# A change to a kernel

A Trainium2 kernel in Tile for eight cores. Each change is traced through the code before it is run; then its result is given, and at the end why.

## The inputs

From the reference program:

~~~python
D_MODEL = 1024
BATCH = 1
SEQ = 256
DEPTH = 2
CHUNK = 64
Q_BLOCK = 128
EPS = 1e-6
A_HEADS = 8
A_NOPE = 64
A_ROPE = 32
A_VDIM = 64
A_QLORA = 256
A_KVLORA = 128
ROPE_THETA = 10000.0
B_HEADS = 4
B_DIM = 64
POOL_WINDOWS = (2, 4, 8, 16)
POOL_CH = 64
A_WIDTH = A_HEADS * A_VDIM
B_WIDTH = B_HEADS * B_DIM
C_WIDTH = len(POOL_WINDOWS) * POOL_CH
D_MIX = A_WIDTH + B_WIDTH + C_WIDTH
A_IN = A_QLORA + A_KVLORA + A_ROPE
B_IN = 3 * B_WIDTH
D_IN = A_IN + B_IN + C_WIDTH
N_GROUPS = 4
EXPERTS_PER_GROUP = 8
TOP_K_INNER = 2
D_EXPERT = 256
kernel_name = 'hybrid_mla_stickbreak_pool_hmoe'
_drawn_inputs = setup_float32
def setup_float32(seed: int = 0) -> dict:
    key = jax.random.key(0)
    ks = jax.random.split(key, 20)
    L, D = DEPTH, D_MODEL
    def nrm(k, shape, fan_in):
        return jax.random.normal(k, shape, jnp.float32) * (fan_in ** -0.5)
    def gain(k, shape):
        return 1.0 + 0.02 * jax.random.normal(k, shape, jnp.float32)
    return {
        'x': jax.random.normal(ks[0], (BATCH, SEQ, D), jnp.float32),
        'norm1_g': gain(ks[1], (L, D)),
        'w_in': nrm(ks[2], (L, D, D_IN), D),
        'q_norm_g': gain(ks[3], (L, A_QLORA)),
        'w_uq': nrm(ks[4], (L, A_QLORA, A_HEADS * (A_NOPE + A_ROPE)), A_QLORA),
        'kv_norm_g': gain(ks[5], (L, A_KVLORA)),
        'w_ukv': nrm(ks[6], (L, A_KVLORA, A_HEADS * (A_NOPE + A_VDIM)), A_KVLORA),
        'pool_w': nrm(ks[7], (L, len(POOL_WINDOWS), POOL_CH, POOL_CH), POOL_CH),
        'pool_scale': gain(ks[8], (L, C_WIDTH)),
        'w_out': nrm(ks[9], (L, D_MIX, D), D_MIX),
        'norm2_g': gain(ks[10], (L, D)),
        'w_group': nrm(ks[11], (L, D, N_GROUPS), D),
        'b_group': 0.01 * jax.random.normal(ks[12], (L, N_GROUPS), jnp.float32),
        'w_expert': nrm(ks[13], (L, D, N_GROUPS * EXPERTS_PER_GROUP), D),
        'b_expert': 0.01 * jax.random.normal(ks[14], (L, N_GROUPS * EXPERTS_PER_GROUP), jnp.float32),
        'w_gate': nrm(ks[15], (L, N_GROUPS, EXPERTS_PER_GROUP, D, D_EXPERT), D),
        'w_up': nrm(ks[16], (L, N_GROUPS, EXPERTS_PER_GROUP, D, D_EXPERT), D),
        'w_down': nrm(ks[17], (L, N_GROUPS, EXPERTS_PER_GROUP, D_EXPERT, D), D_EXPERT),
        'final_g': gain(ks[18], (D,)),
    }
def setup_float32(seed=0):
    import zlib
    import numpy as np
    out = dict(_drawn_inputs(seed))
    spreads = {}
    factors = {'q_norm_g': 8.0, 'kv_norm_g': 2.823, 'b_group': 3.026, 'final_g': 8.481, 'b_expert': 3.218}
    for name, (base, spread) in spreads.items():
        noise = np.random.default_rng([zlib.crc32(name.encode()), seed]).standard_normal(out[name].shape)
        drawn = base * np.exp(spread * noise) if base else spread * noise
        out[name] = __import__('jax').numpy.asarray(drawn.astype(out[name].dtype))
    for name, factor in factors.items():
        out[name] = (out[name] * factor).astype(out[name].dtype)
    return out
def setup_inputs():
    return {k: jnp.asarray(v).astype(jnp.bfloat16) for k, v in setup_float32(0).items()}
~~~

## The kernel

This version passes the check below. Parts that the changes do not touch are left out, as marked.

~~~python
import numpy as np
import concourse.bass as bass
from concourse import mybir
BF = mybir.dt.bfloat16
F16 = mybir.dt.float16
F32 = mybir.dt.float32
U16 = mybir.dt.uint16
ALU = mybir.AluOpType
ACT = mybir.ActivationFunctionType
AX = mybir.AxisListType
ALLC = ("core_a", "core_b", "hbm")
G8 = [list(range(8))]
# ... lines 13 to 28 left out
for _n, _w in (("ident", 128), ("nident", 128), ("ident_big", 128), ("mneg", 128), ("lneg", 128), ("neg8", 128),
               ("utri", 128), ("ones", 128), ("iota1", 32)):
# ... lines 31 to 33 left out
def _consts():
# ... lines 35 to 41 left out
    put("ident_big", BIG * (p == c))
    put("mneg", -BIG * (p >= c))
# ... lines 44 to 46 left out
    put("ones", 1.0)
# ... lines 48 to 50 left out
    for g, w in enumerate((2, 4, 8, 16)):
# ... lines 52 to 72 left out
def kernel(tc, ins, outs):
    nc = tc.nc
    a16, es_np, wm_np, f32_np, mk_np = _consts()
    cc_d = nc.inline_tensor(np.concatenate([a16.view(np.uint16), f32_np.view(np.uint16)], 1), name="cc")
# ... lines 77 to 80 left out
    idb_d = nc.inline_tensor(np.eye(128).astype(ml_dtypes.bfloat16), name="idb")
# ... lines 82 to 84 left out
    with tc.sbuf_pool(name="cst", bufs=1) as cp, tc.sbuf_pool(name="wk", bufs=1) as wk, tc.sbuf_pool(name="wp", bufs=6) as wp, \
            tc.psum_pool(name="psa", bufs=5) as ppa, tc.psum_pool(name="psb", bufs=3) as ppb, \
            tc.manual_schedule(engines={mybir.EngineType.PE, mybir.EngineType.Activation, mybir.EngineType.DVE, mybir.EngineType.SP}):
        def ps(shape=(128, 512), dt=F32):
            return ppa.tile(list(shape), dt, tag="psa", name="psa")
        def psB(shape=(128, 512), dt=F32):
# ... lines 91 to 96 stand in the diff
        c16 = cct[:, 0:C16_W].bitcast(F16)
        cf = cct[:, C16_W:C16_W + 520].bitcast(F32)
        es = cp.tile([32, 1024], F16, name="es")
# ... lines 100 to 115 stand in the diff
        epst = {}
        for key, v in (("1", EPS), ("k", EPS * EPS), ("q", 96 * EPS * EPS), ("1024", 1024 * EPS)):
            epst[key] = cp.tile([128, 1], F32, name=f"eps{key}")
            nc.gpsimd.memset(epst[key][:], v)
        def keep_warm(n, after=None):
            pw_ = psB()
# ... lines 122 to 131 stand in the diff
        wr = [cp.tile([128, 36], BF, name=f"wr{l}") for l in range(2)]
        wrf = [cp.tile([128, 36], F32, name=f"wrf{l}") for l in range(2)]
        pw = [cp.tile([64, 32], BF, name=f"pw{l}") for l in range(2)]
        bias = cp.tile([128, 2, 36], BF, name="bias")
        wgu = [[None] * 4 for l in range(2)]
        wd = [cp.tile([128, 4, 2, 1024], BF, name=f"wd{l}") for l in range(2)]
        gbc = cp.tile([128, 128], BF, name="gbc")
        wmt = cp.tile([128, 384], F16, name="wmt")
        qk = [cp.tile([98, 2, 256], (F32, F16)[l], name=f"qk{l}") for l in range(2)]
        bulk = []
        def bdma(o, i):
            d = nc.sync.dma_start(out=o, in_=i)
            n = len(bulk)
            if n >= 4:
                tc.add_manual_dep(d.ins, bulk[n - 4].name, SYNC, reason="bulk pacing")
            bulk.append(d.ins)
        def gate(n, behind):
# ... lines 149 to 159 stand in the diff
                         (wA[l][:, :, 512:576], w[:, :, bass.ds(hb * 64 + 672, 64)]),
                         (wA[l][:, :, 576:608], w[:, :, bass.ds(pid * 32 + 928, 32)]),
                         (wA[l][:, :, 608:672], w[:, :, bass.ds(hb * 64 + 1184, 64)])):
                if l == 0:
                    nc.sync.dma_start(out=a, in_=b)
                else:
                    bdma(a, b)
        def load_small(l, eng):
            eng.dma_start(out=wuq[l][:, :, 0:96], in_=ins["w_uq"][l].rearrange("(k p) c -> p k c", p=128))
            eng.dma_start(out=wukv[l][:], in_=ins["w_ukv"][l])
        def swaps(l):
            e = (nc.gpsimd, nc.vector)[l]
            e.tensor_copy(wA[l][:, :, 416:432], wA[l][:, :, 400:416])
            e.tensor_copy(wA[l][:, :, 432:448], wA[l][:, :, 384:400])
            e.tensor_copy(wuq[l][:, :, 96:112], wuq[l][:, :, 80:96])
            e.tensor_copy(wuq[l][:, :, 112:128], wuq[l][:, :, 64:80])
        def load_small2(l, eng, eng2):
            nc.sync.dma_start(out=pw[l][:], in_=ins["pool_w"][l, bass.ds(hb, 1), :, bass.ds((pid % 2) * 32, 32)].rearrange("a c d -> (a c) d"))
            o = ins["w_out"][l]
# ... lines 179 to 181 left out
            eng2.dma_start(out=wr[l][:, 0:32], in_=ins["w_expert"][l])
            eng2.dma_start(out=wr[l][:, 32:36], in_=ins["w_group"][l])
        def load_moe(l):
            for e in range(4):
                wgu[l][e] = wp.tile([128, 8, 512], BF, tag="wgu", name=f"wgu{l}{e}")
                for hh in range(2):
                    ks = slice(hh * 4, hh * 4 + 4)
                    bdma(wgu[l][e][:, ks, 0:256], ins["w_gate"][l, 0, e].rearrange("(k p) f -> p k f", p=128)[:, ks])
                    bdma(wgu[l][e][:, ks, 256:512], ins["w_up"][l, 0, e].rearrange("(k p) f -> p k f", p=128)[:, ks])
            for e in range(4):
                for f in range(2):
                    bdma(wd[l][:, e, f], ins["w_down"][l, 0, e, f * 128:f * 128 + 128, :])
        R_G2, R_GQ, R_GK, R_FIN, R_PS = 0, 16, 20, 22, 30
        pq_ = nc.gpsimd.dma_start
        pq_(out=rowsq[0:4, :], in_=ins["q_norm_g"].rearrange("l (k p) -> (l k) p", p=128))
        pq_(out=rowsq[4:6, :], in_=ins["kv_norm_g"].rearrange("l (k p) -> (l k) p", p=128))
        pq_(out=qk[0][96:98], in_=mk_d[:, :, :])
        pq_(out=rows2[0:16, :], in_=ins["norm2_g"].rearrange("l (k p) -> (l k) p", p=128))
        pq_(out=rows2[30:32, 0:32], in_=ins["pool_scale"][:, :])
# ... lines 201 to 204 left out
        nc.sync.dma_start(out=wmt[:], in_=wm_d[bass.ds(hb, 1)].rearrange("a p c -> (a p) c"))
        load_small2(0, nc.sync, nc.gpsimd)
        nc.sync.dma_start(out=xsl[:], in_=x[0, :, bass.ds(nc.sync.snap(pid * 128), 128)].rearrange("(t p) d -> p t d", p=128))
        pq_(out=bias[:, :, 0:32], in_=ins["b_expert"][:, :].unsqueeze(0).broadcast_to([128, 2, 32]))
        pq_(out=bias[:, :, 32:36], in_=ins["b_group"][:, :].unsqueeze(0).broadcast_to([128, 2, 4]))
# ... lines 210 to 215 left out
        nc.sync.dma_start(out=gbc[:], in_=ins["final_g"][bass.ds(nc.sync.snap(pid * 128), 128)].unsqueeze(0).broadcast_to([128, 128]))
        load_moe(1)
        def C(n, rows=128):
            return c16[0:rows, C16[n][0]:C16[n][1]]
        gp = ps((128, 1024), BF)
        nc.tensor.transpose(gp[:, 0:16], rows1[:], idb[0:16, 0:16])
        g1c = cp.tile([128, 16], F32, name="g1c")
        nc.vector.tensor_copy(g1c[:], gp[:, 0:16])
        def act(o, i, f, **kw):
            return nc.scalar.activation(o, i, f, **kw)
        def rsq(o, i, key, scale=1.0, n=128):
            act(o, i, ACT.Ln, bias=epst[key][0:n, :], scale=scale)
            return act(o, o, ACT.Exp, scale=-0.5)
        xg = cp.tile([128, 8, 256], F16, name="xg0")
        x_all = cp.tile([128, 8, 2, 128], F16, name="x_all")
# ... lines 231 to 252 stand in the diff
        gsl = cp.tile([128, 4], F32, name="gsl")
        def prep_gains():
            gp2 = psB((128, 1024), BF)
            nc.tensor.transpose(gp2[:, 0:32], rows2[:], idb[0:32, 0:32])
            nc.vector.tensor_copy(gcol[:], gp2[:, 0:32])
        def prep_late(l):
            if l == 0:
                nc.vector.tensor_scalar_mul(g2x[:], gcol[:, R_G2:R_G2 + 16], 32.0)
                nc.vector.tensor_copy(gsl[:, 0:1], g1c[:, bass.ds(pid_v + 8, 1)])
                nc.vector.tensor_copy(gsl[:, 1:2], gcol[:, bass.ds(pid_v + R_G2, 1)])
                nc.vector.tensor_copy(gsl[:, 2:3], gcol[:, bass.ds(pid_v + (R_G2 + 8), 1)])
            nc.vector.tensor_scalar(wrf[l][:], wr[l][:], gsl[:, 1 + l:2 + l], 32.0, ALU.mult, ALU.mult)
# ... lines 265 to 271 stand in the diff
        lg_all = cp.tile([128, 8, 74], F32, name="lg_all")
        rec = cp.tile([128, 8, 128], F16, name="rec")
        va = cp.tile([128, 2, 128], F16, name="va")
        nc.gpsimd.memset(va[:], 1.0)
        def gather(dst, src, pat, how="repeat"):
            with tc.collective(replica_groups=G8, shared_outs=[dst], sems=1) as cc:
                (recv,) = cc.sems
                inc = cc.remote_dma_broadcast_einops(dst, src, remote_sem=recv, **{how: pat})
                cc.wait_inc(recv, inc, acquire=[dst])
        ones1 = onesf[:, 0:1]
# ... lines 282 to 288 stand in the diff
            dge = wk.tile([128, 2, 128], BF, name="dge")
            dgef = dge[:].rearrange("p t c -> p (t c)")
            rbc = wk.tile([128, 256], F32, name="rbc")
            rt_tok = wk.tile([128, 2], F32, name="rt_tok")
            csr = wk.tile([64, 256], F32, name="csr")
            def norms():
                for t in range(2):
                    nc.vector.tensor_scalar_mul(dg[:, t, :], idb[:], ssq[:, t:t + 1])
                nc.gpsimd.tensor_copy(dge[:], dg[:])
                pr_ = psB()
                nc.tensor.matmul(pr_[:, 0:256], onesf[:], dg[:].rearrange("p t c -> p (t c)"), start=True, stop=True)
                rsq(rbc[:], pr_[:, 0:256], "1", scale=1.0 / 1024)
                nc.gpsimd.tensor_tensor(csr[:], cf[0:64, 0:256], rbc[0:64, :], ALU.mult)
                rsq(rt_tok[:], ssq[:], "1", scale=1.0 / 1024)
            def proj(c0, parts, p=None):
                p = ps() if p is None else p
                n = 8 * len(parts)
                i = 0
                for xx in parts:
                    for k in range(8):
# ... lines 309 to 386 stand in the diff
            nc.tensor.matmul(sc[:, 128:384], qTl[:, 128:256], kTl[:, 0:256], start=True, stop=True)
            sT = ps()
            nc.tensor.matmul(sT[:, 0:256], kTl[:, 0:128], qTl[:, 0:256], start=True, stop=False, skip_group_check=True)
            nc.tensor.matmul(sT[:, 256:384], kTl[:, 128:256], qTl[:, 128:256], start=False, stop=False, skip_group_check=True)
            ez = wk.tile([128, 384], F32, name="ez")
            lz = wk.tile([128, 384], F32, name="lz")
            sp = wk.tile([128, 384], F16, name="sp")
            az = wk.tile([128, 384], F16, name="az")
            act(ez[:], z[:, 0:384], ACT.Exp, scale=0.125)
            nc.vector.tensor_scalar_min(ez[:], ez[:], float(2.0 ** 60))
            act(lz[:], ez[:], ACT.Ln, bias=1.0)
            mx = wk.tile([128, 2], F32, name="mx")
            dgm = wk.tile([128, 2, 128], BF, name="dgm")
            for t in range(2):
                a, b = ((0, 128), (128, 384))[t]
# ... lines 402 to 429 stand in the diff
            nc.tensor.matmul(z[:, 128:256], C("neg8"), sp[:, 256:384], start=False, stop=True, skip_group_check=True)
            act(az[:], z[:, 0:384], ACT.Exp, scale=0.125)
            pd = psB()
            nc.tensor.matmul(pd[0:64, 0:256], vu[:, 0, 32:96], wmt[:, 0:256], start=True, stop=False)
            nc.tensor.matmul(pd[0:64, 128:256], vu[:, 1, 32:96], wmt[:, 256:384], start=False, stop=True)
            dT = wk.tile([64, 256], F16, name="dT")
            nc.vector.tensor_copy(dT[:], pd[0:64, 0:256])
            mixed = wk.tile([128, 256], F16, name="mixed")
            pya = ps()
            nc.tensor.matmul(pya[:, 0:256], va[:, 0, :], pT[:, 0:256], start=True, stop=False)
            nc.tensor.matmul(pya[:, 128:256], va[:, 1, :], pT[:, 256:384], start=False, stop=True)
            if l == 0:
                prep_gains()
            pyc = psB()
            nc.tensor.matmul(pyc[0:32, 0:256], pw[l][:], dT[:], start=True, stop=True)
            pyb = psB()
            nc.tensor.matmul(pyb[0:32, 0:256], vu[:, 0, 0:32], az[:, 0:256], start=True, stop=False)
            last = nc.tensor.matmul(pyb[0:32, 128:256], vu[:, 1, 0:32], az[:, 256:384], start=False, stop=True)
            keep_warm(8, last)
            den = wk.tile([64, 256], F32, name="den")
            act(den[:], pya[64:128, 0:256], ACT.Ln)
            act(den[:], den[:], ACT.Exp, scale=-1.0)
            nc.vector.tensor_tensor(mixed[0:64, :], pya[0:64, 0:256], den[:], ALU.mult)
            nc.vector.tensor_scalar_mul(mixed[96:128, :], pyc[0:32, 0:256], gcol[0:32, R_PS + l:R_PS + l + 1])
            nc.vector.tensor_copy(mixed[64:96, :], pyb[0:32, 0:256])
            gather(every[:], mixed[:], "R p f -> S p R f")
            if l == 0:
                tpx = ps((128, 1024), BF)
                for t in range(2):
                    nc.tensor.transpose(tpx[:, t * 128:t * 128 + 128], xsl[:, t, :], idb[:])
                nc.vector.tensor_copy(xres[0][:], tpx[:, 0:256])
                nc.scalar.copy(xr16[0][:], tpx[:, 0:256])
            prep_late(l)
            pT2 = ps()
# ... lines 464 to 468 left out
            nc.vector.tensor_tensor(xn[:], pT2[:, 0:256], xcur[:], ALU.add)
            sqx = wk.tile([128, 256], BF, name="sqx")
            act(sqx[:], xn[:], ACT.Square)
            plg = ps()
# ... lines 473 to 478 left out
            gather(lg_all[:], lgs[:], "R p f -> S p R f")
            pK = psB()
            for t in range(2):
                for r in range(8):
                    nc.tensor.matmul(pK[:, t * 128:t * 128 + 128], every[:, r, t * 128:t * 128 + 128], wo[l][:, r, :], start=(r == 0), stop=False)
                last = nc.tensor.matmul(pK[:, t * 128:t * 128 + 128], xr16[l][:, t * 128:t * 128 + 128], C("ident"), start=False, stop=True)
            keep_warm(14, last)
            xk = wk.tile([128, 2, 128], F16, name="xk")
            nc.scalar.copy(xk[:].rearrange("p t d -> p (t d)"), pK[:, 0:256])
            gather(x_all[:].rearrange("p r t d -> p r (t d)"), xk[:].rearrange("p t d -> p (t d)"), "R p f -> S p R f")
            ls = wk.tile([128, 2, 37], F32, name="ls")
            rt = wk.tile([128, 2], F32, name="rt")
            m = nc.vector.tensor_reduce(rt[:], lg_all[:, :, 36:74:37].rearrange("p r c -> p c r"), AX.X, ALU.add)
            if l == 0:
                gate(20, m)
            rsq(rt[:], rt[:], "1024")
            nc.vector.tensor_reduce(ls[:].rearrange("p t c -> p (t c)"), lg_all[:].rearrange("p r c -> p c r"), AX.X, ALU.add)
# ... lines 496 to 500 left out
            for t in range(2):
                nc.vector.scalar_tensor_tensor(lg[:, t, :], ls[:, t, 0:36], rt[:, t:t + 1], bias[:, l, :], ALU.mult, ALU.add)
            nc.vector.tensor_reduce(gm[:], lg[:, :, 32:36], AX.X, ALU.max)
            for t in range(2):
                nc.vector.tensor_scalar(pen[:, t, :], lg[:, t, 32:36], gm[:, t:t + 1], -1e30, ALU.is_lt, ALU.mult)
            nc.vector.tensor_tensor(elm[:].rearrange("p t (g e) -> p t g e", g=4), lg[:, :, 0:32].rearrange("p t (g e) -> p t g e", g=4),
                                    pen[:].unsqueeze(3).broadcast_to([128, 2, 4, 8]), ALU.add)
            for t in range(2):
                nc.vector.max(top[:, t, :], elm[:, t, :])
            sel = wk.tile([128, 2, 32], F16, name="sel")
            nc.vector.tensor_tensor(sel[:], elm[:], top[:, :, 1:2].broadcast_to([128, 2, 32]), ALU.is_ge)
# ... lines 512 to 514 left out
            nc.tensor.matmul(pc[:, 32:64], C("ones"), sel[:, 0, :], start=False, stop=True)
# ... lines 516 to 532 left out
            tl = nc.scalar.preload_act_table_set("silu_and_others")
            ts = wk.tile([128, 8, 128], F16, name="ts")
            for h in range(2):
# ... lines 536 to 542 left out
                if h == 0:
                    nc.vector.tensor_tensor(ts[:, 0:4, :], pg[:].rearrange("p (r s) -> p r s", r=4),
                                            gs4.unsqueeze(2).broadcast_to([128, 4, 128]), ALU.mult)
                else:
                    for rr in range(4):
                        act(ts[:, 4 + rr, :], pg[:, rr * 128:rr * 128 + 128], ACT.Copy, scale=gs4[:, rr:rr + 1])
            wsum = wk.tile([128, 2], F32, name="wsum")
            nc.vector.scalar_tensor_tensor(wsum[:], e2[:], 1.0, gs[:], ALU.add, ALU.mult)
            nc.vector.reciprocal(wsum[:], wsum[:])
            cmb = wk.tile([128, 2, 32], F32, name="cmb")
            for t in range(2):
                nc.vector.scalar_tensor_tensor(cmb[:, t, :], ee[:, t, :], wsum[:, t:t + 1], sel[:, t, :], ALU.mult, ALU.mult)
            slr = wk.tile([128, 2, 6], BF, name="slr")
            for t in range(2):
                nc.vector.tensor_copy(slr[:, t, 2:6], cmb[:, t, bass.ds(pid_v * 4, 4)])
            nc.vector.tensor_copy(slr[:, :, 0], rt[:])
            nc.vector.tensor_tensor(slr[:, :, 1], rt[:], slr[:, :, 0], ALU.subtract)
            psl = psB()
            for t in range(2):
                nc.tensor.matmul(psl[:, 0:6], P[:, t].rearrange("p e s -> p (e s)"), slr[:, t, :], start=(t == 0), stop=(t == 1))
            pgu = ps()
            for k in range(8):
                for e in range(4):
                    last_gu = nc.tensor.matmul(pgu[32 * e:32 * e + 32, :], ts[:, k, 32 * e:32 * e + 32], wgu[l][e][:, k, :], start=(k == 0), stop=(k == 7),
                                     tile_position=(0, 32 * e))
            rslot = wk.tile([128, 2], F32, name="rslot")
            nc.vector.tensor_copy(rslot[:, 1:2], psl[:, 0:1])
            nc.vector.tensor_tensor(rslot[:, 0:1], rslot[:, 1:2], psl[:, 1:2], ALU.add)
            cslot = wk.tile([128, 1], F32, name="cslot")
            for e in range(4):
                nc.vector.tensor_tensor(cslot[32 * e:32 * e + 32, :], rslot[32 * e:32 * e + 32, 0:1], psl[32 * e:32 * e + 32, 2 + e:3 + e], ALU.mult)
            pp2 = psB((128, 1024), F16)
            for t in range(2):
                tt = nc.tensor.transpose(pp2[0:32, t * 128:t * 128 + 128], pos[:, t, :], C("ident"))
            posT = wk.tile([32, 256], F16, name="posT")
            nc.vector.tensor_copy(posT[:], pp2[0:32, 0:256])
            sil = wk.tile([128, 256], F32, name="sil")
            si = act(sil[:], pgu[:, 0:256], ACT.Silu, scale=rslot[:, 0:1])
            tl = nc.scalar.preload_act_table_set("natural_log_exp_and_others")
            hid = wk.tile([128, 256], F16, name="hid")
            nc.vector.scalar_tensor_tensor(hid[:], pgu[:, 256:512], cslot[:], sil[:], ALU.mult, ALU.mult)
            def scat(r2, after=None):
                pb = psB()
                for rr in range(2):
                    r = 2 * r2 + rr
                    mm = nc.tensor.matmul(pb[:, rr * 256:rr * 256 + 256], es[:, r * 128:r * 128 + 128], posT[:], start=True, stop=True)
                nc.vector.tensor_scalar(PT[:, 2 * r2:2 * r2 + 2, :].rearrange("p r t -> p (r t)"), pb[:], cf[:, 256:257], None, ALU.is_equal)
            scat(0)
            ph = ps((128, 1024), F16)
            for f in range(2):
                nc.tensor.transpose(ph[:, f * 128:f * 128 + 128], hid[:, f * 128:f * 128 + 128], C("ident"))
            hT = wk.tile([128, 2, 128], F16, name="hT")
            nc.vector.tensor_copy(hT[:].rearrange("p f s -> p (f s)"), ph[:, 0:256])
            ysl = wk.tile([128, 8, 128], F16, name="ysl")
            for hh in range(2):
                py = ps()
                for f in range(2):
                    for e in range(4):
                        last_dn = nc.tensor.matmul(py[32 * e:32 * e + 32, :], hT[:, f, 32 * e:32 * e + 32], wd[l][:, e, f, hh * 512:hh * 512 + 512],
                                         start=(f == 0), stop=(f == 1), tile_position=(0, 32 * e))
# ... lines 603 to 605 left out
                else:
                    nc.scalar.copy(dst, py[:])
            gather(rec[:], ysl[:], "R p S f -> S p R f", how="rearrange")
            for r2 in range(1, 4):
                scat(r2, last_dn)
            keep_warm(4, last_dn)
            if l == 0:
                swaps(1)
            pay = wk.tile([128, 256], F16, name="pay")
            s2 = wk.tile([128, 2], F32, name="s2")
            pxx = ps()
            if l == 0:
                for r in range(8):
                    m = nc.tensor.matmul(pxx[:, 0:256], rec[:, r, :], PT[:, r, :], start=(r == 0), stop=(r == 7))
                    if r == 0:
                        gate(38, m)
# ... lines 622 to 628 stand in the diff
                for t in range(2):
# ... lines 630 to 636 stand in the diff
                    for r in range(8):
                        nc.tensor.matmul(pxx[:, t * 128:t * 128 + 128], PT[:, r, t * 128:t * 128 + 128], rec[:, r, :], start=(r == 0), stop=(r == 7))
                xf = wk.tile([128, 256], F32, name="xf")
                for t in range(2):
                    tsl = slice(t * 128, t * 128 + 128)
# ... lines 642 to 649 stand in the diff
                gate(41, m)
            hi = nxt[:]
        rf = wk.tile([128, 2], F32, name="rf")
        rsq(rf[:], ssq[:], "1", scale=1.0 / 1024)
        ob = xt
        for t in range(2):
            src = nxt[:, :, t * 128:t * 128 + 128]
            dst = ob[:, t, :].rearrange("p (r d) -> p r d", r=8)
            if t == 0:
                nc.vector.tensor_scalar_mul(dst, src, rf[:, t:t + 1])
            else:
                act(dst, src, ACT.Copy, scale=rf[:, t:t + 1])
            (nc.sync, nc.scalar)[t].dma_start(out=out[0, t * 128:t * 128 + 128, :], in_=ob[:, t, :])
~~~

## The check

Each version is built for the chip and then run in the instruction-level simulator with its race detector on. The run must end, and the outputs must be finite and agree with the reference within bounds. A version can fail by a data race, a semaphore race, a deadlock, NaN or inf, wrong values, a read of memory that it has not written, or a refusal by the build. The simulator fills memory that was never written with NaN and refuses most reads of bytes that still belong to an earlier tile. Tile gives a tile its slot at its first write; tiles of one tag take their slots in the order in which the code first writes them, while other ready work may be reordered; a deadlock over slots is found when the kernel is built. The race detector takes semaphore waits and drains, with what follows from them, as order. Queue order serves between TensorE's matmuls and transposes, except in the row-tile case below; on another engine it does not order a compute instruction's write after an earlier compute instruction's read, whatever the distance. It also counts as data races, when nothing orders them, two engines on one PSUM bank and 32-partition quadrant, reads included; two matmuls from different row tiles of one tiling mode into one bank and quadrant; and two Pool instructions in which different Q7 cores both read or both write the same 16 partitions, the cores being counted from each operand's start partition. A wait on an engine's compute instruction covers its earlier compute instructions. Most reads of SBUF or PSUM bytes last written under another tensor's name are refused, padding included.

## Change 1, to the kernel above

~~~diff
--- before.py
+++ after.py
@@ -91,6 +91,7 @@
             return ppb.tile(list(shape), dt, tag="psb", name="psb")
         x = ins["x"]
         xt = cp.tile([128, 2, 1024], BF, name="xt")
+        xo = cp.tile([32, 1024], BF, name="xo")
         xsl = cp.tile([128, 2, 128], BF, name="xsl")
         idb = cp.tile([128, 128], BF, name="idb")
         cct = cp.tile([128, C16_W + 520], U16, name="cct")
@@ -100,16 +101,25 @@
         rows1 = cp.tile([16, 128], BF, name="rows1")
         rows2 = cp.tile([32, 128], BF, name="rows2")
         rowsq = cp.tile([8, 128], BF, name="rowsq")
+        wA = [cp.tile([128, 8, 672], BF, name=f"wA{l}") for l in range(2)]
+        pid = nc.sync.partition_id()
+        nc.scalar.dma_start(out=idb[:], in_=idb_d[:, :])
+        nc.scalar.dma_start(out=rows1[:], in_=ins["norm1_g"].rearrange("l (k p) -> (l k) p", p=128))
+        nc.sync.dma_start(out=xo[:], in_=x[0, bass.ds(nc.sync.snap(pid * 32), 32), :])
+        w0 = ins["w_in"][0].rearrange("(k p) c -> p k c", p=128)
+        nc.sync.dma_start(out=wA[0][:, :, 256:416], in_=w0[:, :, 256:416])
+        nc.sync.dma_start(out=wA[0][:, :, 0:256], in_=w0[:, :, 0:256])
         for t in range(2):
             nc.sync.dma_start(out=xt[:, t, :], in_=x[0, t * 128:(t + 1) * 128, :])
-        nc.scalar.dma_start(out=idb[:], in_=idb_d[:, :])
-        nc.scalar.dma_start(out=rows1[:], in_=ins["norm1_g"].rearrange("l (k p) -> (l k) p", p=128))
         nc.scalar.preload_act_table_set("natural_log_exp_and_others")
         warm = cp.tile([128, 512], BF, name="warm")
         nc.vector.memset(warm[:], 0.0)
         onesf = cp.tile([128, 128], F32, name="onesf")
         ec = cp.tile([128, 2, 128], BF, name="ec")
         nc.vector.memset(onesf[:], 1.0)
+        inv1 = cp.tile([128, 2, 128], F32, name="inv1")
+        nc.gpsimd.memset(inv1[:, 0], 1.0 / 128)
+        nc.gpsimd.memset(inv1[:, 1], 1.0 / 256)
         nc.gpsimd.memset(ec[:, 0], EPS * 8 / 1024)
         nc.gpsimd.memset(ec[:, 1], EPS * 16 / 1024)
         nc.gpsimd.memset(rows2[:], 0.0)
@@ -122,10 +132,8 @@
             for i in range(n):
                 m = nc.tensor.matmul(pw_[:], warm[:, 0:128], warm[:], start=True, stop=True)
         keep_warm(7)
-        pid = nc.sync.partition_id()
         pid_v = nc.vector.partition_id()
         hb = nc.sync.snap(pid // 2)
-        wA = [cp.tile([128, 8, 672], BF, name=f"wA{l}") for l in range(2)]
         wuq = [cp.tile([128, 2, 128], BF, name=f"wuq{l}") for l in range(2)]
         wukv = [cp.tile([128, 128], BF, name=f"wukv{l}") for l in range(2)]
         wo = [cp.tile([128, 8, 128], BF, name=f"wo{l}") for l in range(2)]
@@ -149,11 +157,8 @@
             tc.add_manual_dep(bulk[n], behind.ins.name, SYNC, reason="bulk pacing behind an exchange")
         def load_attn(l):
             w = ins["w_in"][l].rearrange("(k p) c -> p k c", p=128)
-            q = nc.sync.dma_start if l == 0 else bdma
-            q(out=wA[l][:, :, 256:416], in_=w[:, :, 256:416]) if l == 0 else q(wA[l][:, :, 256:416], w[:, :, 256:416])
-            if l == 0:
-                nc.sync.dma_start(out=wA[l][:, :, 0:256], in_=w[:, :, 0:256])
-            else:
+            if l == 1:
+                bdma(wA[l][:, :, 256:416], w[:, :, 256:416])
                 bdma(wA[l][:, 0:4, 0:256], w[:, 0:4, 0:256])
                 bdma(wA[l][:, 4:8, 0:256], w[:, 4:8, 0:256])
             for a, b in ((wA[l][:, :, 448:512], w[:, :, bass.ds(hb * 64 + 416, 64)]),
@@ -231,22 +236,24 @@
         nxt = cp.tile([128, 8, 256], F16, name="nxt")
         ssq_all = cp.tile([128, 8, 2], F32, name="ssq_all")
         PT = cp.tile([128, 8, 256], F16, name="PT")
-        xl = x_all[:].rearrange("p r t d -> p r (t d)")
         ssq = wk.tile([128, 2], F32, name="ssq")
         junk = PT[:, 0:4, :].rearrange("p r t -> p (r t)")
-        act(junk, xt[:, 0, :], ACT.Square, accum_out=ssq[:, 0:1])
-        for k2 in range(4):
-            tp = ps((128, 1024), BF)
-            for t in range(2):
+        def load_x():
+            for k2 in range(4):
+                tp = ps((128, 1024), BF)
+                for t in range(2):
+                    for kk in range(2):
+                        k = 2 * k2 + kk
+                        nc.tensor.transpose(tp[:, kk * 256 + t * 128:kk * 256 + t * 128 + 128], xt[:, t, k * 128:(k + 1) * 128], idb[:])
                 for kk in range(2):
                     k = 2 * k2 + kk
-                    nc.tensor.transpose(tp[:, kk * 256 + t * 128:kk * 256 + t * 128 + 128], xt[:, t, k * 128:(k + 1) * 128], idb[:])
-            for kk in range(2):
-                k = 2 * k2 + kk
-                src = tp[:, kk * 256:kk * 256 + 256]
-                act(xg[:, k, :], src, ACT.Copy, scale=g1c[:, k:k + 1])
-                nc.vector.scalar_tensor_tensor(xl[:, k, :], src, g1c[:, k:k + 1], xg[:, k, :], ALU.mult, ALU.subtract)
-        act(junk, xt[:, 1, :], ACT.Square, accum_out=ssq[:, 1:2])
+                    src = tp[:, kk * 256:kk * 256 + 256]
+                    if k2 in (0, 3):
+                        act(xg[:, k, :], src, ACT.Copy, scale=g1c[:, k:k + 1])
+                    else:
+                        nc.vector.tensor_scalar_mul(xg[:, k, :], src, g1c[:, k:k + 1])
+            for t in range(2):
+                act(junk, xt[:, t, :], ACT.Square, accum_out=ssq[:, t:t + 1])
         gcol = cp.tile([128, 32], F32, name="gcol")
         gcq = cp.tile([128, 8], F32, name="gcq")
         g2x = cp.tile([128, 16], F32, name="g2x")
@@ -265,7 +272,8 @@
         def prep_gq():
             gq_p = psB((128, 1024), BF)
             nc.tensor.transpose(gq_p[:, 0:6], rowsq[0:6, :], idb[0:6, 0:6])
-            nc.vector.tensor_copy(gcq[:, 0:6], gq_p[:, 0:6])
+            nc.vector.tensor_scalar_mul(gcq[:, 0:4], gq_p[:, 0:4], 96 ** -0.5)
+            nc.vector.tensor_copy(gcq[:, 4:6], gq_p[:, 4:6])
         xres = [cp.tile([128, 256], F32, name=f"xres{i}") for i in range(2)]
         xr16 = [cp.tile([128, 256], F16, name="xr16")] * 2
         every = cp.tile([128, 8, 256], F16, name="every")
@@ -282,7 +290,9 @@
         onesbb = cp.tile([128, 128], BF, name="onesbb")
         onesb = onesbb[:, 0:1]
         nc.gpsimd.memset(onesbb[:], 1.0)
-        hi, lo = xg, xl
+        hi = xg
+        lat = cp.tile([128, 8, 32], F16, name="lat")
+        lat_all = x_all[:].rearrange("p r t d -> p r (t d)")
         xcur = xres[0]
         for l in range(2):
             dg = wk.tile([128, 2, 128], F32, name="dg")
@@ -309,78 +319,144 @@
                         nc.tensor.matmul(p[:, 0:256], wA[l][:, k, c0:c0 + 128], xx[:, k, :], start=(i == 0), stop=(i == n - 1))
                         i += 1
                 return p
-            both = (hi, lo) if l == 0 else (hi,)
             qkl = qk[l]
             ch = wk.tile([128, 3, 256], F16, name="ch")
-            cl = wk.tile([128, 3, 256], F16, name="cl")
             sq = wk.tile([128, 3, 256], F16, name="sq")
             def latent(p, c):
                 g = gcq[:, 4 + l:5 + l] if c == 2 else gcq[:, 2 * l + c:2 * l + c + 1]
                 nc.vector.tensor_scalar_mul(ch[:, c, :], p[:, 0:256], g)
                 act(sq[:, c, :], p[:, 0:256], ACT.Square, scale=0.25)
-                if l == 0:
-                    nc.vector.scalar_tensor_tensor(cl[:, c, :], p[:, 0:256], g, ch[:, c, :], ALU.mult, ALU.subtract)
-            cparts = (ch, cl) if l == 0 else (ch,)
-            if l == 0:
-                tl = [ps() for _ in range(3)]
-                cols = (256, 0, 128)
+            one = (hi,)
+            if l == 0:
+                xoT = wk.tile([128, 8, 32], F32, name="xoT")
+                xop = wk.tile([128, 2, 8, 32], F16, name="xop")
+                sqo = wk.tile([128, 8, 32], BF, name="sqo")
+                tpo = psB((128, 1024), BF)
                 for k in range(8):
-                    for j in range(3):
-                        nc.tensor.matmul(tl[j][:, 0:256], wA[l][:, k, cols[j]:cols[j] + 128], hi[:, k, :], start=(k == 0), stop=False)
+                    nc.tensor.transpose(tpo[:, k * 32:k * 32 + 32], xo[:, k * 128:k * 128 + 128], idb[0:32, 0:32])
+                tpv = tpo[:, 0:256].rearrange("p (k t) -> p k t", k=8)
+                nc.vector.tensor_tensor(xoT[:], tpv, g1c[:, 0:8].unsqueeze(2).broadcast_to([128, 8, 32]), ALU.mult)
+                act(sqo[:], tpv, ACT.Square)
+                nc.vector.tensor_copy(xop[:, 0], xoT[:])
+                nc.vector.tensor_tensor(xop[:, 1], xoT[:], xop[:, 0], ALU.subtract)
                 prep_gq()
-                for j, c in ((0, 2), (1, 0), (2, 1)):
+                cols = (256, 0, 128, 384)
+                pl = psB()
+                for j in range(4):
                     for k in range(8):
-                        nc.tensor.matmul(tl[j][:, 0:256], wA[l][:, k, cols[j]:cols[j] + 128], lo[:, k, :], start=False, stop=(k == 7))
-                    if j == 1:
-                        norms()
-                    latent(tl[j], c)
+                        nc.tensor.matmul(pl[:, j * 64:j * 64 + 64], wA[l][:, k, cols[j]:cols[j] + 128], xop[:, :, k, :], start=(k == 0), stop=(k == 7))
+                px = psB()
+                for k in range(8):
+                    nc.tensor.matmul(px[:, 0:32], onesbb[:], sqo[:, k, :], start=(k == 0), stop=(k == 7))
+                r1 = wk.tile([128, 32], F32, name="r1")
+                rsq(r1[:], px[:, 0:32], "1", scale=1.0 / 1024)
+                load_x()
+                plv = pl[:, 0:256].rearrange("p (j h t) -> p j h t", j=4, h=2)
+                ca = wk.tile([128, 4, 32], F32, name="ca")
+                cb = wk.tile([128, 4, 32], F32, name="cb")
+                nc.vector.tensor_copy(ca[:], plv[:, :, 0, :])
+                nc.vector.tensor_tensor(ca[:], plv[:, :, 1, :], ca[:], ALU.add)
+                nc.vector.tensor_tensor(ca[:], ca[:], r1[:].unsqueeze(1).broadcast_to([128, 4, 32]), ALU.mult)
+                nc.vector.tensor_tensor(cb[:], ca[:], ca[:], ALU.mult)
+                pr2 = psB()
+                nc.tensor.matmul(pr2[:, 0:32], inv1[:, 0], cb[:, 0, :], start=True, stop=True)
+                nc.tensor.matmul(pr2[:, 32:64], inv1[:, 1], cb[:, 1, :], start=True, stop=False)
+                nc.tensor.matmul(pr2[:, 32:64], inv1[:, 1], cb[:, 2, :], start=False, stop=True)
+                kr_t = wk.tile([64, 32], F32, name="kr_t")
+                nc.vector.tensor_tensor(kr_t[:], ca[0:64, 3, :], cf[0:64, bass.ds(nc.vector.snap(pid_v * 32), 32)], ALU.mult)
+                kr_f = wk.tile([32, 32], F32, name="kr_f")
+                nc.vector.tensor_tensor(kr_f[:], kr_t[0:32, :], kr_t[32:64, :], ALU.add)
+                nc.vector.tensor_copy(lat[0:32, 6, :], kr_f[:])
+                nc.vector.tensor_tensor(lat[0:32, 7, :], kr_f[:], lat[0:32, 6, :], ALU.subtract)
+                r2 = wk.tile([128, 2, 32], F32, name="r2")
+                rsq(r2[:].rearrange("p j t -> p (j t)"), pr2[:, 0:64], "1")
+                nc.vector.tensor_tensor(ca[:, 1:3, :], ca[:, 1:3, :], gcq[:, 0:2].unsqueeze(2).broadcast_to([128, 2, 32]), ALU.mult)
+                nc.vector.tensor_scalar_mul(ca[:, 0, :], ca[:, 0, :], gcq[:, 4:5])
+                nc.vector.tensor_tensor(ca[:, 0, :], ca[:, 0, :], r2[:, 0, :], ALU.mult)
+                nc.vector.tensor_tensor(ca[:, 1:3, :], ca[:, 1:3, :], r2[:, 1:2, :].broadcast_to([128, 2, 32]), ALU.mult)
+                nc.vector.tensor_copy(lat[:, 0:3, :], ca[:, 0:3, :])
+                nc.vector.tensor_tensor(lat[:, 3:6, :], ca[:, 0:3, :], lat[:, 0:3, :], ALU.subtract)
+                gather(lat_all, lat[:].rearrange("p j t -> p (j t)"), "R p f -> S p R f")
+                norms()
             else:
-                p = proj(256, both)
+                p = proj(256, one)
                 norms()
                 latent(p, 2)
-                p = proj(0, both)
+                p = proj(0, one)
                 latent(p, 0)
-                p = proj(128, both)
+                p = proj(128, one)
                 latent(p, 1)
-            np_ = len(cparts)
-            pkb = ps()
-            nc.tensor.matmul(pkb[0:64, 0:256], C("ones")[:, 0:64], sq[:, 2, :], start=True, stop=False)
-            nc.tensor.matmul(pkb[0:64, 0:256], ec[:, 0, 0:64], dgef, start=False, stop=True)
-            pk = psB()
-            for i, cc_ in enumerate(cparts):
-                nc.tensor.matmul(pk[0:64, 0:256], wukv[l][:, 0:64], cc_[:, 2, :], start=(i == 0), stop=(i == np_ - 1))
-            rkb = wk.tile([64, 256], F32, name="rkb")
-            rsq(rkb[:], pkb[0:64, 0:256], "k", scale=0.125, n=64)
-            nc.vector.tensor_tensor(qkl[0:64, 1, :], pk[0:64, 0:256], rkb[:], ALU.mult)
-            p4 = proj(384, both)
             bqk = wk.tile([128, 2, 256], F16, name="bqk")
-            tmpk = wk.tile([64, 256], F32, name="tmpk")
-            nc.vector.tensor_tensor(bqk[64:128, 0, :], p4[64:128, 0:256], rbc[64:128, :], ALU.mult)
-            nc.vector.tensor_tensor(tmpk[:], p4[0:64, 0:256], csr[:], ALU.mult)
-            nc.vector.tensor_tensor(qkl[64:96, 1, :], tmpk[0:32, :], tmpk[32:64, :], ALU.add)
-            pqb = ps()
-            for c in range(2):
-                nc.tensor.matmul(pqb[:, 0:256], C("ones"), sq[:, c, :], start=(c == 0), stop=False)
-            nc.tensor.matmul(pqb[:, 0:256], ec[:, 1, :], dgef, start=False, stop=True)
-            pq = ps()
-            for c in range(2):
-                for i, cc_ in enumerate(cparts):
-                    nc.tensor.matmul(pq[:, 0:256], wuq[l][:, c, :], cc_[:, c, :], start=(c == 0 and i == 0), stop=(c == 1 and i == np_ - 1))
-            rqb = wk.tile([128, 256], F32, name="rqb")
-            rsq(rqb[:], pqb[:, 0:256], "q", scale=6.0)
-            tmpq = wk.tile([128, 256], F32, name="tmpq")
+            z = psB()
+            def stick_scores():
+                nc.tensor.matmul(z[:, 0:256], bqk[64:128, 1, 0:128], bqk[64:128, 0, 0:256], start=True, stop=False, skip_group_check=True)
+                nc.tensor.matmul(z[:, 256:384], bqk[64:128, 1, 128:256], bqk[64:128, 0, 128:256], start=False, stop=False, skip_group_check=True)
+                nc.tensor.matmul(z[:, 0:128], C("ident_big"), C("mneg"), start=False, stop=False, skip_group_check=True)
+                nc.tensor.matmul(z[:, 256:384], C("ident_big"), C("mneg"), start=False, stop=True, skip_group_check=True)
+            vu = wk.tile([128, 2, 96], F16, name="vu")
+            def proj_vu():
+                pvu = psB()
+                for t in range(2):
+                    for k in range(8):
+                        nc.tensor.matmul(pvu[:, t * 96:t * 96 + 96], hi[:, k, t * 128:t * 128 + 128], wA[l][:, k, 576:672],
+                                         start=(k == 0), stop=(k == 7))
+                for t in range(2):
+                    act(vu[:, t, :], pvu[:, t * 96:t * 96 + 96], ACT.Copy, scale=rt_tok[:, t:t + 1])
             csq = wk.tile([128, 256], F32, name="csq")
-            nc.vector.tensor_tensor(csq[64:128, :], cf[64:128, 0:256], pq[64:128, 0:256], ALU.mult)
-            nc.vector.tensor_tensor(qkl[0:64, 0, :], pq[0:64, 0:256], rqb[0:64, :], ALU.mult)
-            nc.vector.tensor_tensor(tmpq[64:128, :], csq[64:128, :], rqb[64:128, :], ALU.mult)
-            nc.vector.tensor_tensor(qkl[64:96, 0, :], tmpq[64:96, :], tmpq[96:128, :], ALU.add)
-            p5 = proj(512, (hi,), psB())
-            nc.vector.tensor_tensor(bqk[64:128, 1, :], p5[0:64, 0:256], rbc[0:64, :], ALU.mult)
-            z = psB()
-            nc.tensor.matmul(z[:, 0:256], bqk[64:128, 1, 0:128], bqk[64:128, 0, 0:256], start=True, stop=False, skip_group_check=True)
-            nc.tensor.matmul(z[:, 256:384], bqk[64:128, 1, 128:256], bqk[64:128, 0, 128:256], start=False, stop=False, skip_group_check=True)
-            nc.tensor.matmul(z[:, 0:128], C("ident_big"), C("mneg"), start=False, stop=False, skip_group_check=True)
-            nc.tensor.matmul(z[:, 256:384], C("ident_big"), C("mneg"), start=False, stop=True, skip_group_check=True)
+            if l == 0:
+                p4 = proj(384, one)
+                nc.vector.tensor_tensor(bqk[64:128, 0, :], p4[64:128, 0:256], rbc[64:128, :], ALU.mult)
+                p5 = proj(512, one)
+                nc.vector.tensor_tensor(bqk[64:128, 1, :], p5[0:64, 0:256], rbc[0:64, :], ALU.mult)
+                stick_scores()
+                proj_vu()
+                la = lat_all.rearrange("p r (j t) -> p r j t", j=8)
+                pq = ps()
+                for i, (c, j) in enumerate(((0, 1), (1, 2), (0, 4), (1, 5))):
+                    nc.tensor.matmul(pq[:, 0:256], wuq[l][:, c, :], la[:, :, j, :], start=(i == 0), stop=(i == 3))
+                pk = ps()
+                for j in range(2):
+                    nc.tensor.matmul(pk[0:64, 0:256], wukv[l][:, 0:64], la[:, :, 3 * j, :], start=(j == 0), stop=(j == 1))
+                pv = ps()
+                for t in range(2):
+                    for j in range(2):
+                        nc.tensor.matmul(pv[:, t * 64:t * 64 + 64], la[:, 4 * t:4 * t + 4, 3 * j, :], wukv[l][:, 64:128], start=(j == 0), stop=(j == 1))
+                nc.vector.tensor_tensor(qkl[64:96, 1, :].rearrange("p (r t) -> p r t", r=8), la[0:32, :, 6, :], la[0:32, :, 7, :], ALU.add)
+                nc.vector.tensor_tensor(csq[64:128, :], pq[64:128, 0:256], cf[64:128, 0:256], ALU.mult)
+                nc.scalar.copy(qkl[0:64, 1, :], pk[0:64, 0:256])
+                nc.vector.tensor_tensor(qkl[64:96, 0, :], csq[64:96, :], csq[96:128, :], ALU.add)
+                nc.scalar.copy(qkl[0:64, 0, :], pq[0:64, 0:256])
+            else:
+                pkb = ps()
+                nc.tensor.matmul(pkb[0:64, 0:256], C("ones")[:, 0:64], sq[:, 2, :], start=True, stop=False)
+                nc.tensor.matmul(pkb[0:64, 0:256], ec[:, 0, 0:64], dgef, start=False, stop=True)
+                pk = psB()
+                nc.tensor.matmul(pk[0:64, 0:256], wukv[l][:, 0:64], ch[:, 2, :], start=True, stop=True)
+                rkb = wk.tile([64, 256], F32, name="rkb")
+                rsq(rkb[:], pkb[0:64, 0:256], "k", scale=0.125, n=64)
+                nc.vector.tensor_tensor(qkl[0:64, 1, :], pk[0:64, 0:256], rkb[:], ALU.mult)
+                p4 = proj(384, one)
+                tmpk = wk.tile([64, 256], F32, name="tmpk")
+                nc.vector.tensor_tensor(bqk[64:128, 0, :], p4[64:128, 0:256], rbc[64:128, :], ALU.mult)
+                nc.vector.tensor_tensor(tmpk[:], p4[0:64, 0:256], csr[:], ALU.mult)
+                nc.vector.tensor_tensor(qkl[64:96, 1, :], tmpk[0:32, :], tmpk[32:64, :], ALU.add)
+                pqb = ps()
+                for c in range(2):
+                    nc.tensor.matmul(pqb[:, 0:256], C("ones"), sq[:, c, :], start=(c == 0), stop=False)
+                nc.tensor.matmul(pqb[:, 0:256], ec[:, 1, :], dgef, start=False, stop=True)
+                pq = ps()
+                for c in range(2):
+                    nc.tensor.matmul(pq[:, 0:256], wuq[l][:, c, :], ch[:, c, :], start=(c == 0), stop=(c == 1))
+                rqb = wk.tile([128, 256], F32, name="rqb")
+                rsq(rqb[:], pqb[:, 0:256], "k", scale=0.0625)
+                tmpq = wk.tile([128, 256], F32, name="tmpq")
+                nc.vector.tensor_tensor(csq[64:128, :], cf[64:128, 0:256], pq[64:128, 0:256], ALU.mult)
+                nc.vector.tensor_tensor(qkl[0:64, 0, :], pq[0:64, 0:256], rqb[0:64, :], ALU.mult)
+                nc.vector.tensor_tensor(tmpq[64:128, :], csq[64:128, :], rqb[64:128, :], ALU.mult)
+                nc.vector.tensor_tensor(qkl[64:96, 0, :], tmpq[64:96, :], tmpq[96:128, :], ALU.add)
+                p5 = proj(512, one, psB())
+                nc.vector.tensor_tensor(bqk[64:128, 1, :], p5[0:64, 0:256], rbc[0:64, :], ALU.mult)
+                stick_scores()
             qTl, kTl = qkl[:, 0, :], qkl[:, 1, :]
             sc = ps()
             nc.tensor.matmul(sc[:, 0:128], qTl[:, 0:128], kTl[:, 0:128], start=True, stop=True)
@@ -402,28 +478,23 @@
                 nc.vector.tensor_reduce(mx[:, t:t + 1], sc[:, a:b], AX.X, ALU.max)
                 nc.vector.tensor_scalar_mul(dgm[:, t, :], C("nident"), mx[:, t:t + 1])
             dgmf = dgm[:].rearrange("p t c -> p (t c)")
-            pv = ps()
-            for t in range(2):
-                nc.tensor.matmul(pv[:, 128 + t:129 + t], sq[:, 2, t * 128:t * 128 + 128], C("ones")[:, 0:1], start=True, stop=False)
-                nc.tensor.matmul(pv[:, 128 + t:129 + t], dge[:, t, :], ec[:, 0, 0:1], start=False, stop=True)
-                for i, cc_ in enumerate(cparts):
-                    nc.tensor.matmul(pv[:, t * 64:t * 64 + 64], cc_[:, 2, t * 128:t * 128 + 128], wukv[l][:, 64:128], start=(i == 0), stop=(i == np_ - 1))
-            rk = wk.tile([128, 2], F32, name="rk")
-            rsq(rk[:], pv[:, 128:130], "k", scale=0.125)
-            vu = wk.tile([128, 2, 96], F16, name="vu")
-            pvu = psB()
-            for t in range(2):
-                for k in range(8):
-                    nc.tensor.matmul(pvu[:, t * 96:t * 96 + 96], hi[:, k, t * 128:t * 128 + 128], wA[l][:, k, 576:672],
-                                     start=(k == 0), stop=(k == 7))
-            for t in range(2):
-                nc.vector.tensor_scalar_mul(va[:, t, 0:64], pv[:, t * 64:t * 64 + 64], rk[:, t:t + 1])
+            if l == 0:
+                nc.vector.tensor_copy(va[:, :, 0:64], pv[:, 0:128].rearrange("p (t d) -> p t d", t=2))
+            else:
+                pv = ps()
+                for t in range(2):
+                    nc.tensor.matmul(pv[:, 128 + t:129 + t], sq[:, 2, t * 128:t * 128 + 128], C("ones")[:, 0:1], start=True, stop=False)
+                    nc.tensor.matmul(pv[:, 128 + t:129 + t], dge[:, t, :], ec[:, 0, 0:1], start=False, stop=True)
+                    nc.tensor.matmul(pv[:, t * 64:t * 64 + 64], ch[:, 2, t * 128:t * 128 + 128], wukv[l][:, 64:128], start=True, stop=True)
+                rk = wk.tile([128, 2], F32, name="rk")
+                rsq(rk[:], pv[:, 128:130], "k", scale=0.125)
+                proj_vu()
+                for t in range(2):
+                    nc.vector.tensor_scalar_mul(va[:, t, 0:64], pv[:, t * 64:t * 64 + 64], rk[:, t:t + 1])
             nc.tensor.matmul(sT[:, 0:256], onesbb[:], dgmf, start=False, stop=False, skip_group_check=True)
             nc.tensor.matmul(sT[:, 256:384], onesbb[:], dgmf[:, 128:256], start=False, stop=True, skip_group_check=True)
             pT = wk.tile([128, 384], F16, name="pT")
             act(pT[:], sT[:, 0:384], ACT.Exp)
-            for t in range(2):
-                act(vu[:, t, :], pvu[:, t * 96:t * 96 + 96], ACT.Copy, scale=rt_tok[:, t:t + 1])
             nc.vector.scalar_tensor_tensor(sp[:], z[:, 0:384], 0.125, lz[:], ALU.mult, ALU.max)
             nc.tensor.matmul(z[:, 0:256], C("lneg"), sp[:, 0:256], start=False, stop=False, skip_group_check=True)
             nc.tensor.matmul(z[:, 256:384], C("lneg"), sp[:, 256:384], start=False, stop=False, skip_group_check=True)
@@ -622,7 +693,6 @@
                 xm = xres[0]
                 nc.vector.tensor_tensor(xm[:], pxx[:, 0:256], xn[:], ALU.add)
                 nc.vector.tensor_scalar_mul(pay[:], xm[:], gsl[:, 0:1])
-                gather(nxt[:], pay[:], "R p f -> S p R f")
                 sqy = wk.tile([128, 256], BF, name="sqy")
                 act(sqy[:], xm[:], ACT.Square)
                 pq2 = ps()
@@ -630,7 +700,6 @@
                     nc.tensor.matmul(pq2[:, t:t + 1], sqy[:, t * 128:t * 128 + 128], onesb, start=True, stop=True)
                 nc.vector.tensor_copy(s2[:], pq2[:, 0:2])
                 nc.scalar.copy(xr16[1][:], xm[:])
-                keep_warm(7)
                 xcur = xm
             else:
                 for t in range(2):
@@ -642,8 +711,14 @@
                     nc.vector.tensor_tensor(xf[:, tsl], pxx[:, tsl], xk[:, t, :], ALU.add)
                     nc.vector.tensor_tensor(pay[:, tsl], xf[:, tsl], gbc[:], ALU.mult)
                     act(junk[:, 0:128], xf[:, tsl], ACT.Square, accum_out=s2[:, t:t + 1])
-                gather(nxt[:], pay[:], "R p f -> S p R f")
-            gather(ssq_all[:], s2[:], "R p f -> S p R f")
+            with tc.collective(replica_groups=G8, shared_outs=[nxt[:], ssq_all[:]], sems=2) as cc:
+                c1, c2 = cc.sems
+                i1 = cc.remote_dma_broadcast_einops(nxt[:], pay[:], remote_sem=c1, repeat="R p f -> S p R f")
+                i2 = cc.remote_dma_broadcast_einops(ssq_all[:], s2[:], remote_sem=c2, repeat="R p f -> S p R f")
+                cc.wait_inc(c1, i1, acquire=[nxt[:]])
+                cc.wait_inc(c2, i2, acquire=[ssq_all[:]])
+            if l == 0:
+                keep_warm(7)
             ssq = wk.tile([128, 2], F32, name="ssq")
             m = nc.vector.tensor_reduce(ssq[:], ssq_all[:].rearrange("p r t -> p t r"), AX.X, ALU.add)
             if l == 0:
~~~

### Trace

1. The hunks in order.
 - New `xo` [32,1024] BF. The `wA` allocation, `pid` and first loads move up; `inv1` F32 is added.
 - `load_attn(0)` loses the columns already loaded.
 - `load_x()` replaces the inline transposes (psa x4) and drops the low halves in `xl`.
 - `prep_gq` scales q gains by `96 ** -0.5`.
 - `lat` [128,8,32] F16 is new; `x_all`'s bytes become `lat_all`.
 - Layer 0 computes latents for 32 tokens per core (psb `tpo`, `pl`, `px`, `pr2`) and gathers `lat`. Layer 1 keeps the old path, with `rqb` rescaled.
 - `va` for layer 0 comes straight from `pv`.
 - The `nxt` and `ssq_all` gathers merge into one collective with `sems=2`.

2. Early loads. Is anything read before it exists? `pid` is set above `nc.sync.snap(pid * 32)`, and `hb` still follows it. `wA[0][:, :, 0:416]` is loaded by two DMAs, 448:672 by `load_attn(0)`, and 416:448 by `swaps(0)`, whose call falls among the omitted lines. Core 0 takes rows 0:32 and core 7 takes rows 224:256, inside 256.

3. `tpo`. Eight transposes of `xo[:, k*128:...]`, [32,128] to [128,32], fill columns 0:256 of a BF bank. DVE reads it for `xoT` and ACT for `sqo`; Tile serialises two engines on one bank of a tensor. `xoT` is F32 and the split `xop[:,0]`, `xop[:,1]` carries its high and low halves. Each VectorE instruction has one PSUM input, the limit the Trainium skill gives in its PSUM page.

4. `pl`. For j=0 the columns are 256:384 (kv latent), for j=1 0:128, j=2 128:256, j=3 384:512. Each j writes 64 columns, k=0 with start and k=7 with stop. Does start at j=1 damage j=0? It clears bits over the bank, not data, and group j=0 has already ended. The last group, 192:256, is equally closed. `pr2` works the same way: columns 0:32 are one finished group, then 32:64 starts with j=1 and accumulates j=2 onto bits that remain set.

5. Slot order. psb takes `tpo`, `gq_p`, `pl`, `px`, `pr2`, `pr_`, `z`, `pvu` in turn over three slots. `px` needs `tpo` or an earlier tile free; their readers `xoT` and `sqo` precede it on their engines. `pr2` follows `r1`, which frees `px`, and `pr_` needs `gq_p` or `pl`, whose readers `gcq` and `ca` come earlier. psa has four `tp`, later `p4`, `p5`, then `pq`, `pk`, `pv`, `sc`, `sT`: five live at most. `pv` is drained after the reductions of `sc`, which do not depend on any later psa tile. No cycle appears.

6. Latent arithmetic. `r1` is the token scale from unscaled squares; `ca` is (high + low) times `r1`. `inv1` of 1/128 gives the kv mean and 1/256 over j=1,2 the q mean. Gains `gcq[:, 0:2]` and `gcq[:, 4:5]` are layer 0's q and kv columns. For layer 1, `sq` holds p²/16, so the mean over 256 needs 16/256 = 0.0625, and the removed factor 96 sits in the gain. The values agree.

7. Rope key. `kr_t` is `ca[0:64, 3, :]` times `cf[0:64, pid*32:+32]`; rows 0:32 and 32:64 are added into `kr_f`. Two SBUF inputs in different quadrants are the case that Tile orders. Results go to `lat[0:32, 6, :]` and `lat[0:32, 7, :]`.

8. Who writes `lat`? `nc.vector.tensor_copy(lat[:, 0:3, :], ...)` covers j=0..2 on 128 partitions. The subtraction into `lat[:, 3:6, :]` covers j=3..5 on 128 partitions. Indices j=6,7 are written on partitions 0:32 alone. The declaration `lat = cp.tile([128, 8, 32], F16, name="lat")` has no memset beside it, unlike `va`, `onesbb` and `rows2`, which have one. So partitions 32:128, elements 192:256, or 128 bytes per partition on 96 partitions, have no writer.

9. Who reads those bytes? `gather(lat_all, lat[:].rearrange("p j t -> p (j t)"), "R p f -> S p R f")` names the whole tile: all 128 partitions and all 256 elements. The source of the remote DMA includes the unwritten block. Does a consumer limit it? The later reads `la[0:32, :, 6, :]` and `la[0:32, :, 7, :]` touch partitions 0:32, and the matmuls use j=0..5, so the stray values never reach arithmetic. But the transfer itself reads the unwritten memory, on every core and every schedule. This is a read of never-written memory, counted as a failure by the check; only a simulator that lets DMA carry NaN silently would miss it.

10. Gathered operands. `la[:, 4*t:4*t+4, 3*j, :]` gives 4x32 = 128 token columns in rank order: t=0 takes cores 0..3, tokens 0:128. `pq` uses j=1,2 then 4,5 with the matching `wuq` halves. `qkl[64:96, 1]` and `qkl[64:96, 0]` lie on different free ranges from the ACT copies' partitions 0:64. `rt_tok` is written by `norms()` before `proj_vu()`.

11. Reuse of `x_all` and the merged collective. `x_all` next receives `xk` after the `la` readers, through another collective carrying it in `shared_outs`. In the merged one, `c1` counts `i1` for `nxt` and `c2` counts `i2` for `ssq_all`; each wait acquires its own buffer, so neither count can be met by the other transfer. `pay` and `s2` are both complete in each branch before it.

12. Weighing. Bank groups, slots, scales and the semaphores hold by the printed lines. The certain fault is the source of the `lat` gather, of which partitions 32:128 at j=6,7 are never written. It is met at the first collective of layer 0, before any later result. The forecast is a refusal for reading unwritten memory; the remaining doubt is whether a DMA source that no consumer uses is checked.

Verdict before the run: it reads memory that it has not written, or goes out of bounds (chance of passing: 30 in 100).

### Result

The version was refused by the build.

~~~text
AssertionError: matmul: the stationary operand (lhsT) lowers to [[2048, 128], [256, 4], [1, 32]], which must be a [K, M] pattern with exactly one free dimension (got 3 dims including the partition dim); slice or rearrange lhsT so its free dims merge (the compiler back end: "RHS AP can only have one free dimension")
~~~

## Trying a fix

The message names a matmul whose stationary operand has two free dims. It is `la[:, 4 * t:4 * t + 4, 3 * j, :]` in the added `pv` loop: `x_all` has 2048 elements a partition, four ranks lie 256 apart, each with 32 adjacent tokens. They would merge only at a rank step of 32. Step 10 counted the 128 columns but not their dims. The `pq` and `pk` matmuls pass `la` as moving operand. The repair here packs the two kv parts token by token; `ch`, idle in layer 0, has the layout that layer 1 uses and costs no space. No other printed stationary operand has this form. Separately, steps 8 and 9 stand: the gather reads unwritten `lat` indices 6 and 7 on partitions 32:128, so a memset covers them.

~~~diff
--- before.py
+++ after.py
@@ -293,4 +293,5 @@
         hi = xg
         lat = cp.tile([128, 8, 32], F16, name="lat")
+        nc.gpsimd.memset(lat[:, 6:8, :], 0.0)
         lat_all = x_all[:].rearrange("p r t d -> p r (t d)")
         xcur = xres[0]
@@ -418,8 +419,10 @@
                 for j in range(2):
                     nc.tensor.matmul(pk[0:64, 0:256], wukv[l][:, 0:64], la[:, :, 3 * j, :], start=(j == 0), stop=(j == 1))
+                for j in range(2):
+                    nc.vector.tensor_copy(ch[:, j, :].rearrange("p (r t) -> p r t", r=8), la[:, :, 3 * j, :])
                 pv = ps()
                 for t in range(2):
                     for j in range(2):
-                        nc.tensor.matmul(pv[:, t * 64:t * 64 + 64], la[:, 4 * t:4 * t + 4, 3 * j, :], wukv[l][:, 64:128], start=(j == 0), stop=(j == 1))
+                        nc.tensor.matmul(pv[:, t * 64:t * 64 + 64], ch[:, j, t * 128:t * 128 + 128], wukv[l][:, 64:128], start=(j == 0), stop=(j == 1))
                 nc.vector.tensor_tensor(qkl[64:96, 1, :].rearrange("p (r t) -> p r t", r=8), la[0:32, :, 6, :], la[0:32, :, 7, :], ALU.add)
                 nc.vector.tensor_tensor(csq[64:128, :], pq[64:128, 0:256], cf[64:128, 0:256], ALU.mult)
~~~

Each `ch[:, j, t * 128:t * 128 + 128]` has one free dim of step 1 and holds ranks 4t to 4t+3 in token order, so the refusal should go with values unchanged. The copies wait for the gather and precede only work that needs it too; SBUF does not grow. The memset precedes the rope writes to `lat`. The remaining risk is a later fault hidden by the early stop, in slots, the merged collective or the bounds. Chance of passing: 77 in 100.

The patched version passed the check.

The run confirms that packing `ch` cures the refusal and that, with the memset in place, the check finds no further fault; the patched version was not run on a chip. The packing was not run without the `lat` memset, so the run does not tell whether the check would have refused the gather. The patch adds two VectorE copies. The forecast's "precede only work that needs it too" is false: `tensor_scalar_min(ez[:], ...)` follows and reads scores of `z` only.

## Why change 1 failed

The rule comes from the build: outside the DoubleRow modes a stationary operand may have one free dimension after merging, and two merge only where the outer step equals the inner count times its step. Before the change the value matmul took `cc_[:, 2, t * 128:t * 128 + 128]`, one run of step 1. The remote send of `lat` falls under another rule: every byte that its source names has to be written first.

On a chip. The build refuses this version, so no program exists and nothing reaches a chip.

The trace in hindsight. Step 10 went wrong. It visited `la[:, 4*t:4*t+4, 3*j, :]`, counted "4x32 = 128 token columns in rank order", and did not write out the strides. `xop[:, :, k, :]` in `pl` likewise has two free dimensions, but as the moving operand.

Steps 8 and 9 describe the printed lines rightly: `lat` at j=6,7 on partitions 32:128 has no writer, and the gather sends the whole tile. No run shows that fault, since the build ended first, and the patched version has a memset there. Step 12 forecast it as the failure, but a refusal by the build comes before any simulated read.

Step 10 is also wrong that `qkl[64:96, 1]` and `qkl[64:96, 0]` lie on different free ranges from the ACT copies: the free ranges are the same, and it is the partitions, 64:96 against 0:64, that keep the writes apart. Nothing in the result turns on it.

To carry over. When a change feeds a matmul from a slice of a multi-dimensional tile, gathered or not, write out the [step, count] pairs of the stationary operand and see that its free dimensions merge into one; counting its columns is not enough.
